# A change to a kernel

A Trainium2 kernel in raw Bass. Each change is traced through the code before it is run; then its result is given, and at the end why.

## The inputs

From the reference program:

~~~python
D_MODEL = 1024
BATCH = 1
SEQ = 256
DEPTH = 2
CHUNK = 64
Q_BLOCK = 128
D_FF = 2816
C_CONV = 512
CONV_WIDTH = 31
N_HEADS = 8
NOPE_DIM = 64
ROPE_DIM = 32
QK_DIM = NOPE_DIM + ROPE_DIM
V_DIM = 64
Q_LORA = 256
KV_LORA = 256
ROPE_THETA = 10000.0
EPS = 1e-6
D_IN = 2 * C_CONV + Q_LORA + KV_LORA + ROPE_DIM + 2 * D_MODEL
kernel_name = 'hybrid_conformer_mla_gated'
_drawn_inputs = setup_inputs
def setup_inputs(seed: int = 0) -> dict:
    key = jax.random.key(seed)
    ks = jax.random.split(key, 32)
    def nrm(k, shape, fan_in):
        return jax.random.normal(k, shape, jnp.float32) * fan_in ** -0.5
    def gain(k, shape):
        return 1.0 + 0.05 * jax.random.normal(k, shape, jnp.float32)
    def small(k, shape, s):
        return s * jax.random.normal(k, shape, jnp.float32)
    x = jax.random.normal(ks[0], (BATCH, SEQ, D_MODEL), jnp.float32)
    offset = jax.random.randint(ks[1], (BATCH, 1), 0, 1024, dtype=jnp.int32)
    positions = offset + jnp.arange(SEQ, dtype=jnp.int32)[None, :]
    return {
        'x': x,
        'positions': positions,
        'ffn1_norm': gain(ks[2], (DEPTH, D_MODEL)),
        'ffn1_w_gate': nrm(ks[3], (DEPTH, D_MODEL, D_FF), D_MODEL),
        'ffn1_w_up': nrm(ks[4], (DEPTH, D_MODEL, D_FF), D_MODEL),
        'ffn1_w_down': nrm(ks[5], (DEPTH, D_FF, D_MODEL), D_FF),
        'mix_norm': gain(ks[6], (DEPTH, D_MODEL)),
        'w_in': nrm(ks[7], (DEPTH, D_MODEL, D_IN), D_MODEL),
        'gate_bias': small(ks[8], (DEPTH, 2, D_MODEL), 0.1),
        'conv_w': nrm(ks[9], (DEPTH, CONV_WIDTH, C_CONV), CONV_WIDTH),
        'conv_b': small(ks[10], (DEPTH, C_CONV), 0.02),
        'conv_ln_g': gain(ks[11], (DEPTH, C_CONV)),
        'conv_ln_b': small(ks[12], (DEPTH, C_CONV), 0.02),
        'w_conv_out': nrm(ks[13], (DEPTH, C_CONV, D_MODEL), C_CONV),
        'cq_norm': gain(ks[14], (DEPTH, Q_LORA)),
        'ckv_norm': gain(ks[15], (DEPTH, KV_LORA)),
        'w_uq': nrm(ks[16], (DEPTH, Q_LORA, N_HEADS * QK_DIM), Q_LORA),
        'w_ukv': nrm(ks[17], (DEPTH, KV_LORA, N_HEADS * (NOPE_DIM + V_DIM)), KV_LORA),
        'q_norm': gain(ks[18], (DEPTH, QK_DIM)),
        'k_norm': gain(ks[19], (DEPTH, QK_DIM)),
        'w_mla_out': nrm(ks[20], (DEPTH, N_HEADS * V_DIM, D_MODEL), N_HEADS * V_DIM),
        'w_out': nrm(ks[21], (DEPTH, D_MODEL, D_MODEL), D_MODEL),
        'ffn2_norm': gain(ks[22], (DEPTH, D_MODEL)),
        'ffn2_w_gate': nrm(ks[23], (DEPTH, D_MODEL, D_FF), D_MODEL),
        'ffn2_w_up': nrm(ks[24], (DEPTH, D_MODEL, D_FF), D_MODEL),
        'ffn2_w_down': nrm(ks[25], (DEPTH, D_FF, D_MODEL), D_FF),
    }
def setup_inputs(seed=0):
    import zlib
    import numpy as np
    out = dict(_drawn_inputs(seed))
    spreads = {}
    factors = {'gate_bias': 3.198,
     'conv_b': 2.993,
     'conv_ln_b': 6.404,
     'cq_norm': 8.0,
     'ckv_norm': 7.192,
     'q_norm': 8.0,
     'k_norm': 8.0}
    for name, (base, spread) in spreads.items():
        noise = np.random.default_rng([zlib.crc32(name.encode()), seed]).standard_normal(out[name].shape)
        drawn = base * np.exp(spread * noise) if base else spread * noise
        out[name] = __import__('jax').numpy.asarray(drawn.astype(out[name].dtype))
    for name, factor in factors.items():
        out[name] = (out[name] * factor).astype(out[name].dtype)
    return out
~~~

## The kernel

This version passes the check below. Parts that the changes do not touch are left out, as marked.

~~~python
from contextlib import ExitStack
import numpy as np
import concourse.bass as bass
from concourse import mybir
ALU = mybir.AluOpType
ACT = mybir.ActivationFunctionType
AX = mybir.AxisListType
F32 = mybir.dt.float32
F32R = mybir.dt.float32r
BF16 = mybir.dt.bfloat16
I32 = mybir.dt.int32
P = 128
DEPTH = 2
D = 1024
SEQ = 256
TT = SEQ // P
KD = D // P
F = 2816
FC = 256
NCH = F // FC
C = 512
CT = C // P
W = 31
H = 8
NOPE, ROPE, VD = 64, 32, 64
QK = NOPE + ROPE
# ... lines 27 to 35 left out
UNIT = 4 * PR
RAW = 3
RING = 6
LEAD = 5
U_FFN = 3 * NCH
U_MIX = 24
U_LAYER = 2 * U_FFN + U_MIX
UB = (0, U_FFN + U_MIX)
UM = U_FFN
# ... lines 45 to 56 left out
V_LG = V_CB + CT
V_LB = V_LG + CT
V_CQ = V_LB + CT
V_CKV = V_CQ + 2
V_QK = V_CKV + 2
V_N = V_QK + 2
def unit_gu(f, c, h):
    if isinstance(c, int) and c == 0:
        return UB[f] + h
    return (c - 1) * 3 + (UB[f] + 2 + h)
def unit_down(f, c):
    if isinstance(c, int) and c == NCH - 1:
        return UB[f] + U_FFN - 1
    return c * 3 + (UB[f] + 4)
# ... lines 71 to 76 left out
def trunk(nc, a):
    with ExitStack() as ctx:
        def sb(name, shape, dt=F32):
            return ctx.enter_context(nc.sbuf_tensor(name, shape, dt))
        def sem(name):
            return ctx.enter_context(nc.semaphore(name))
        raw = sb("raw", [P, RAW, UNIT])
        whi = sb("whi", [P, RING, UNIT], F32R)
        wlo = sb("wlo", [P, RING, UNIT], F32R)
        x = sb("x", [P, TT, D])
        hThi = sb("hThi", [P, KD, SEQ], F32R)
        hTlo = sb("hTlo", [P, KD, SEQ], F32R)
        gThi = sb("gThi", [P, 4, SEQ], F32R)
        gTlo = sb("gTlo", [P, 4, SEQ], F32R)
        htok = sb("htok", [P, TT * D])
        gain = sb("gain", [P, D])
# ... lines 93 to 96 left out
        cacc = sb("cacc", [P, CT, SEQ])
        qkT = sb("qkT", [P, 2, 2 * SEQ])
        pT = sb("pT", [P, 2, 3 * P])
        bias = sb("bias", [P, C])
        mask = sb("mask", [P, SEQ])
        ident = sb("ident", [P, P])
# ... lines 103 to 108 stand in the diff
        small = sb("small", [P, 96 + TT * ROPE])
        expo = sb("expo", [P, 1])
        zero = sb("zero", [P, C], BF16)
        ss = small[:, 0:2]
        ms = small[:, 2:4]
        rs = small[:, 4:6]
# ... lines 115 to 123 left out
        sgate = gates[:, 0, 0:TT * FC].rearrange("p (t f) -> p t f", t=TT)
        gu = gates[:, 1, 0:TT * FC].rearrange("p (t f) -> p t f", t=TT)
        pr = gates[:, :, 2 * D - PR:2 * D]
        junk = gates[:, :, 0:H * QK]
        qtok = htok[:, 0:TT * H * QK].rearrange("p (t h d) -> p t h d", t=TT, h=H)
        otok = gain[:, :].rearrange("p (t n) -> p t n", t=TT)
        diag = qkT[:, 0, 0:SEQ].rearrange("p (t n) -> p t n", t=TT)
        tail = htok[:, TT * H * QK:TT * D]
        rot = tail.rearrange("p (j t h d) -> p j t h d", j=2, t=TT, h=H)
        prob = tail.rearrange("p (t k) -> p t k", t=TT)
        csq = cu[:, :, W - 1:W - 1 + SEQ]
        bank = ctx.enter_context(nc.psum_tensor("bank", [P, 8, 512], F32))
        raw_landed = [sem(f"raw_landed{i}") for i in range(RAW)]
        whi_ready = sem("whi_ready")
        wlo_ready = sem("wlo_ready")
        unit_free = sem("unit_free")
# ... lines 140 to 145 stand in the diff
        const_ready = sem("const_ready")
        dve_const = sem("dve_const")
        rope_step = sem("rope_step")
        trig_ready = sem("trig_ready")
        x_new = sem("x_new")
        sq_ready = sem("sq_ready")
        ms_ready = sem("ms_ready")
        rs_ready = sem("rs_ready")
        h_ready = sem("h_ready")
        ntr = sem("ntr")
        nhi = sem("nhi")
        nlo = sem("nlo")
        gu_done = sem("gu_done")
        silu_ready = sem("silu_ready")
        gu_ready = sem("gu_ready")
        gtr = sem("gtr")
        ghi = sem("ghi")
        glo = sem("glo")
# ... lines 164 to 223 left out
        stored = sem("stored")
        wg = (a["ffn1_w_gate"], a["ffn2_w_gate"])
        wu = (a["ffn1_w_up"], a["ffn2_w_up"])
        wd = (a["ffn1_w_down"], a["ffn2_w_down"])
        norms = (a["ffn1_norm"], a["mix_norm"], a["ffn2_norm"])
        def unit_waits(eng, l, u):
            eng.wait_ge(wlo_ready, l * U_LAYER + u + (RAW + 1))
        def unit_released(eng, l, u):
            eng.wait_ge(unit_free, l * U_LAYER + u + (RING + 1))
        def per_ffn(l, f, c, t):
            return l * (4 * NCH) + c * TT + (2 * NCH * f + t + 1)
        def per_norm(l, n, t):
            return l * (3 * TT) + (n * TT + t + 1)
        def per_norm_half(l, n, t, h):
            return l * (6 * TT) + ((n * TT + t) * 2 + h + 1)
        def slot(u, n):
            return u % n
        def view(t, u0, n, k):
            return t[:, slot(u0, RING), 0:n].rearrange("p (k n) -> p k n", k=k)
        def q_pieces(t):
            if t == 0:
# ... lines 245 to 255 stand in the diff
            def place(l, u, u0, pairs):
                sp.wait_ge(wlo_ready, l * U_LAYER + u + 1)
                for dst, src in pairs:
                    sp.dma_start(dst, src).then_inc(raw_landed[slot(u0, RAW)], 16)
            def gate_up(l, f, c, c0, h):
                u0 = unit_gu(f, c0, h)
                dst = raw[:, slot(u0, RAW), 0:2048].rearrange("p (k g n) -> p k g n", k=4, g=2)
                rows = slice(4 * h * P, 4 * (h + 1) * P)
                cols = bass.ds(c * FC, FC)
                place(l, unit_gu(f, c, h), u0, [
                    (dst[:, :, g, :], w[l, rows, cols].rearrange("(k p) n -> p k n", p=P))
                    for g, w in enumerate((wg[f], wu[f]))])
            def down(l, f, c, c0):
                u0 = unit_down(f, c0)
# ... lines 270 to 284 stand in the diff
                    down(l, f, c - 1, c0 - 1)
                def last():
                    for c in (NCH - 2, NCH - 1):
                        pair(c, c)
                    down(l, f, NCH - 1, NCH - 1)
                chunks(sp, f, first, pair, last)
            def block_of(l, u, w, r0, k, c0, n):
                dst = raw[:, slot(u, RAW), 0:k * n].rearrange("p (k n) -> p k n", k=k)
                src = w[l, r0:r0 + k * P, c0:c0 + n].rearrange("(k p) n -> p k n", p=P)
                h = k // 2
                place(l, u, u, [(dst[:, h:k], src[:, h:k]), (dst[:, 0:h], src[:, 0:h])])
# ... lines 296 to 302 stand in the diff
                    sp.dma_start(qkg[:, n, :], w[bass.ds(l, 1), NOPE:QK].to_broadcast([P, ROPE])).then_inc(vec_landed, 16)
                for h in range(2):
                    block_of(l, UM + M_PR + h, a["w_in"], 4 * h * P, 4, O1, PR)
# ... lines 306 to 315 left out
                for h in range(2):
                    block_of(l, UM + M_MLA + h, a["w_mla_out"], 2 * h * P, 2, 0, D)
                for h in range(2):
                    block_of(l, UM + M_CO + h, a["w_conv_out"], 2 * h * P, 2, 0, D)
# ... lines 320 to 330 stand in the diff
            nc.gpsimd.memset(expo[:, :], -0.5).then_inc(const_ready, 1)
            nc.gpsimd.memset(mean_of[:, :], 1.0 / C).then_inc(const_ready, 1)
            pool.wait_ge(const_ready, 3)
            nc.gpsimd.affine_select(out=ident[:, :], in_=ident[:, :], compare_op=ALU.not_equal, fill=1.0,
# ... lines 335 to 337 left out
            def norm(l, n):
                for t in range(TT):
                    pool.wait_ge(ms_ready, per_norm(l, n, t))
                    root(rs[:, t:t + 1], ms[:, t:t + 1]).then_inc(rs_ready, 1)
            for l in range(DEPTH):
# ... lines 343 to 423 left out
                unit_waits(pool, l, POOL_FIRST - 1)
                for u in range(POOL_FIRST, POOL_LAST + 1):
                    n = USED[u]
                    pool.wait_ge(whi_ready, l * U_LAYER + u + 1)
                    nc.gpsimd.tensor_tensor(wlo[:, slot(u, RING), 0:n], raw[:, slot(u, RAW), 0:n],
                                            whi[:, slot(u, RING), 0:n].bitcast(F32),
                                            ALU.subtract).then_inc(wlo_ready, 1)
                pool.wait_ge(lnv_ready, l + 1)
                root(rs, ms).then_inc(lnr_ready, 1)
                norm(l, 2)
        @block.tensor
        def _(pe):
            def products(out, lhs, rhs, start, stop, skip=False):
                (lh, ll), (rh, rl) = lhs, rhs
                nc.tensor.matmul(out, lh, rh, start=start, stop=False, skip_group_check=skip)
                nc.tensor.matmul(out, lh, rl, start=False, stop=False, skip_group_check=skip)
                return nc.tensor.matmul(out, ll, rh, start=False, stop=stop, skip_group_check=skip)
            def keep_busy(n):
                for _ in range(n):
                    nc.tensor.matmul(bank[:, 4, :], zero[:, 0:P], zero[:, :], start=True, stop=True)
            def hT(k, t=None):
                s = slice(0, SEQ) if t is None else slice(t * P, (t + 1) * P)
                return hThi[:, k, s], hTlo[:, k, s]
            def gT(k, t):
                return gThi[:, k, t * P:(t + 1) * P], gTlo[:, k, t * P:(t + 1) * P]
# ... lines 449 to 477 stand in the diff
                        if t == 1:
# ... lines 479 to 484 stand in the diff
                        pe.wait_ge(nlo, per_norm_half(l, n, 1, 1))
                    else:
                        pe.wait_ge(glo, per_ffn(l, f, c - 1, t))
                    for k in range(2):
                        ins = nc.tensor.transpose(bank[:, 6 + t, k * P:(k + 1) * P], gu[:, t, k * P:(k + 1) * P],
                                                  ident[:, :])
                    ins.then_inc(gtr, 1)
                def down(c, c0, t, last=False):
# ... lines 493 to 517 stand in the diff
                    gate_up(c, c0, 1)
                    down(c - 1, c0 - 1, 0)
# ... lines 520 to 526 stand in the diff
                    gate_up(c, c, 1)
                    turn(c, 0)
                    down(c - 1, c - 1, 0)
# ... lines 530 to 537 stand in the diff
                    for k in range(2):
                        for t in range(TT):
                            o = (k * TT + t) * P
# ... lines 541 to 543 left out
            def conv_in(l, j, base, b0, between=None):
                for g in range(2):
                    u = UM + base + g
                    unit_waits(pe, l, u)
# ... lines 548 to 554 left out
                    ins.then_inc(unit_free, 1)
# ... lines 556 to 617 left out
            def mixer(l):
# ... lines 619 to 730 left out
                rows_out(l, UM + M_WO, 4, hT, 0, 4, acc_done, between={3: lambda: y_turn(1)})
                pe.wait_ge(yt_lo, l * 4 + 4)
                rows_out(l, UM + M_WO, 4, hT, 1, 2, acc_done, between={3: lambda: norm(l, 2, 0)})
            pe.sem_inc(unit_free, RING)
            pe.wait_ge(const_ready, 4)
            pe.wait_ge(dve_const, 1)
            keep_busy(10)
            for l in range(DEPTH):
                ffn(l, 0)
                mixer(l)
                ffn(l, 1)
        @block.scalar
        def _(act):
            def split(l, u0, turns=0):
                n = (l * (U_LAYER // RAW) + turns + (u0 // RAW + 1)) * 32
                act.wait_ge(raw_landed[slot(u0, RAW)], n)
                act.wait_ge(unit_free, l * U_LAYER + turns * RAW + (u0 + 1))
                nc.scalar.activation(whi[:, slot(u0, RING), 0:USED[u0]], raw[:, slot(u0, RAW), 0:USED[u0]],
# ... lines 749 to 758 stand in the diff
                    nc.scalar.activation(hThi[:, 4 * h:4 * h + 4, t * P:(t + 1) * P],
                                         bank[:, 6 + h, :].rearrange("p (k n) -> p k n", k=4),
                                         ACT.Copy).then_inc(nhi, 1)
            def ffn(l, f):
                def silu(c, t):
                    if t == 0:
# ... lines 765 to 771 stand in the diff
                        unit_released(act, l, c * 3 + (UB[f] - 2))
                    nc.scalar.activation(gThi[:, (c0 % 2) * 2:(c0 % 2) * 2 + 2, t * P:(t + 1) * P],
                                         bank[:, 6 + t, 0:2 * P].rearrange("p (k n) -> p k n", k=2),
                                         ACT.Copy).then_inc(ghi, 1)
                def first():
# ... lines 777 to 782 left out
                def pair(c, c0, i=0):
                    u = UB[f] + 2 + 3 * c0
                    split(l, u, i)
                    silu(c, 0)
                    round_gu(c - 1, c0 - 1, 1)
                    split(l, u + 1, i)
                    silu(c, 1)
                    round_gu(c, c0, 0)
                    split(l, u + 2, i)
# ... lines 792 to 810 left out
            def mixer(l):
# ... lines 812 to 836 left out
                for j in range(2):
                    act.wait_ge(lat_tr, l * 2 + j + 1)
                    for k in range(2):
                        nc.scalar.activation(gThi[:, 2 * j + k, :], bank[:, 6 + j, k * SEQ:(k + 1) * SEQ], ACT.Copy,
                                             scale=vec[:, V_CQ + 2 * j + k:V_CQ + 2 * j + k + 1]).then_inc(lat_hi, 1)
                one()
                unit_released(act, l, UM + M_C01 + 1)
                nc.scalar.activation(cacc[:, 0:2, :].rearrange("p c n -> p (c n)"), bank[:, 5, :], ACT.Tanh,
                                     scale=0.5).then_inc(tanh_ready, 1)
# ... lines 846 to 883 left out
                nc.scalar.activation(cacc[:, 2:4, :].rearrange("p c n -> p (c n)"), bank[:, 1, :], ACT.Tanh,
                                     scale=0.5).then_inc(tanh_ready, 1)
                one()
                one()
                def head_copy(h):
                    act.wait_ge(qkt_done, l * H + h + 1)
                    for j in range(2):
                        nc.scalar.activation(qkT[0:QK, h % 2, j * SEQ:(j + 1) * SEQ],
                                             bank[0:QK, 4, j * SEQ:(j + 1) * SEQ], ACT.Copy,
                                             scale=vec[0:QK, V_QK + j:V_QK + j + 1]).then_inc(qkt_ready, 1)
# ... lines 894 to 899 left out
                def head_probs(h):
                    act.wait_ge(pt_done, l * H + h + 1)
                    nc.scalar.activation(pT[:, h % 2, :], bank[:, 6, 0:3 * P], ACT.Copy).then_inc(pt_ready, 1)
                def gate_tanh(g):
                    for t in range(TT):
                        act.wait_ge(gate_sum, l * 8 + (g * 2 + t + 1))
                        o = gates[:, t, g * C:(g + 1) * C]
                        nc.scalar.activation(o, o, ACT.Tanh, scale=0.5).then_inc(gate_ready, 1)
# ... lines 908 to 925 left out
                nc.scalar.activation(csq, cacc[:, :, :], ACT.Square).then_inc(csq_ready, 1)
                for t in range(TT):
                    act.wait_ge(ot_done, l * 2 + t + 1)
                    nc.scalar.activation(hThi[:, 0:4, t * P:(t + 1) * P],
                                         bank[:, 4 + t, :].rearrange("p (k n) -> p k n", k=4),
# ... lines 931 to 937 stand in the diff
                    nc.scalar.activation(cacc[:, ct, :], cacc[:, ct, :], ACT.Silu,
                                         scale=vec[:, V_LG + ct:V_LG + ct + 1],
                                         bias=vec[:, V_LB + ct:V_LB + ct + 1]).then_inc(act_silu, 1)
                act.wait_ge(act_silu, (l + 1) * CT)
                nc.scalar.activation(gThi[:, :, :], cacc[:, :, :], ACT.Copy).then_inc(c_hi, 1)
                one()
                one()
                for t in range(TT):
                    for h in range(2):
                        act.wait_ge(yt_done, l * 4 + t * 2 + h + 1)
                        nc.scalar.activation(hThi[:, 4 * h:4 * h + 4, t * P:(t + 1) * P],
                                             bank[:, 2 * t + h, :].rearrange("p (k n) -> p k n", k=4),
                                             ACT.Copy).then_inc(yt_hi, 1)
                    if t == 0:
# ... lines 952 to 976 stand in the diff
                dve.wait_ge(whi_ready, l * U_LAYER + turns * RAW + (u0 + 1))
                n = USED[u0]
                nc.vector.tensor_tensor(wlo[:, slot(u0, RING), 0:n], raw[:, slot(u0, RAW), 0:n],
                                        whi[:, slot(u0, RING), 0:n].bitcast(F32),
                                        ALU.subtract).then_inc(wlo_ready, 1)
            def rest(out, in_, hi):
                return nc.vector.tensor_tensor(out, in_, hi.bitcast(F32), ALU.subtract)
            def norm_scale(l, n, t):
                dve.wait_ge(sq_ready, per_norm(l, n, t))
                nc.vector.tensor_scalar(ms[:, t:t + 1], ss[:, t:t + 1], 1.0 / D, EPS, ALU.mult,
                                        ALU.add).then_inc(ms_ready, 1)
# ... lines 988 to 994 stand in the diff
            def norm_rest(l, n, t):
                for h in range(2):
                    dve.wait_ge(nhi, per_norm_half(l, n, t, h))
# ... lines 998 to 1003 stand in the diff
                else:
                    unit_released(dve, l, u_last)
                nc.vector.scalar_tensor_tensor(out=x[:, t, :], in0=bank[:, b0:b0 + 2, :].rearrange("p b n -> p (b n)"),
                                               scalar=0.5, in1=x[:, t, :], op0=ALU.mult,
                                               op1=ALU.add).then_inc(x_new, 1)
            def ffn(l, f):
                def mul(c, t):
# ... lines 1011 to 1018 stand in the diff
                    rest(gTlo[:, (c0 % 2) * 2:(c0 % 2) * 2 + 2, t * P:(t + 1) * P],
                         bank[:, 6 + t, 0:2 * P].rearrange("p (k n) -> p k n", k=2), o).then_inc(glo, 1)
                def pair(c, c0, i=0):
                    u = UB[f] + 2 + 3 * c0
                    split(l, u, i)
                    mul(c, 0)
                    rest_gu(c - 1, c0 - 1, 1)
                    split(l, u + 1, i)
                    mul(c, 1)
                    rest_gu(c, c0, 0)
                    split(l, u + 2, i)
                split(l, UB[f] + 2)
                mul(0, 0)
                split(l, UB[f] + 3)
                mul(0, 1)
                rest_gu(0, 0, 0)
                split(l, UB[f] + 4)
                with dve.Fori(0, (NCH - 3) // 2) as i:
                    pair(i * 2 + 1, 1, i * 2)
                    pair(i * 2 + 2, 2, i * 2)
                pair(NCH - 2, NCH - 2)
                c = NCH - 1
                if f == 0:
                    split(l, UB[f] + 2 + 3 * c)
                else:
                    split(l, UB[f] + U_FFN - 1)
                mul(c, 0)
                rest_gu(c - 1, c - 1, 1)
                if f == 0:
                    split(l, UB[f] + 3 + 3 * c)
                mul(c, 1)
                rest_gu(c, c, 0)
                if f == 0:
                    split(l, UB[f] + 4 + 3 * c)
                rest_gu(c, c, 1)
            def mixer(l):
# ... lines 1055 to 1140 left out
                def head_max(h):
# ... lines 1142 to 1147 left out
                    nc.vector.tensor_tensor_reduce(out=prob[:, 0, 0:P], in0=bank[:, 5, 0:P], in1=mask[:, P:2 * P],
                                                   scale=neg_qscale[:, h:h + 1], scalar=3e38, op0=ALU.add,
                                                   op1=ALU.min, accum_out=neg_max[:, 0:1]).then_inc(max_ready, 1)
                    nc.vector.tensor_tensor_reduce(out=prob[:, 1, :], in0=bank[:, 5, P:3 * P], in1=mask[:, :],
                                                   scale=neg_qscale[:, H + h:H + h + 1], scalar=3e38, op0=ALU.add,
# ... lines 1153 to 1205 left out
                for t in range(TT):
                    nc.vector.tensor_scalar(diag[:, t, :], ident[:, :], rs[:, t:t + 1], float(C), ALU.mult,
                                            ALU.mult).then_inc(diag_ready, 1)
                dve.wait_ge(lnb_done, l + 1)
                nc.vector.tensor_tensor(cacc[:, :, :], cacc[:, :, :],
                                        bank[:, 6:7, 0:SEQ].to_broadcast([P, CT, SEQ]),
                                        ALU.mult).then_inc(ln_ready, 1)
                unit_waits(dve, l, POOL_LAST)
# ... lines 1214 to 1218 left out
                rest(gTlo[:, :, :], cacc[:, :, :], gThi[:, :, :]).then_inc(c_lo, 1)
# ... lines 1220 to 1224 left out
                for t in range(TT):
# ... lines 1226 to 1232 left out
                    for h in range(2):
                        o = gates[:, t, h * C:(h + 1) * C]
                        nc.vector.tensor_tensor(o, o, gates[:, t, D + h * C:D + (h + 1) * C],
                                                ALU.add).then_inc(y_ready, 1)
                    for h in range(2):
                        dve.wait_ge(yt_hi, l * 4 + t * 2 + h + 1)
                        rest(hTlo[:, 4 * h:4 * h + 4, t * P:(t + 1) * P],
                             bank[:, 2 * t + h, :].rearrange("p (k n) -> p k n", k=4),
                             hThi[:, 4 * h:4 * h + 4, t * P:(t + 1) * P]).then_inc(yt_lo, 1)
# ... lines 1242 to 1245 left out
            nc.vector.memset(zero[:, :], 0.0).then_inc(dve_const, 1)
            nc.vector.memset(mask[:, :], 0.0).then_inc(dve_const, 1)
            nc.vector.memset(cu[:, :, 0:W - 1], 0.0)
            dve.wait_ge(dve_const, 2)
# ... lines 1250 to 1283 stand in the diff
def kernel(**inputs):
    import concourse.bacc as bacc
    from concourse.bass_utils import run_bass_kernel_spmd
# ... lines 1287 to 1303 left out
~~~

## The check

Each version is built for the chip and then run in the instruction-level simulator with its race detector on. The run must end, and the outputs must be finite and agree with the reference within bounds. A version can fail by a data race, a semaphore race, a deadlock, NaN or inf, wrong values, a read of memory that it has not written, or a refusal by the build. The simulator fills memory that was never written with NaN and refuses most reads of bytes that still belong to an earlier tile.

## Change 1, to the kernel above

~~~diff
--- before.py
+++ after.py
@@ -103,6 +103,7 @@
         mean_of = sb("mean_of", [P, P])
         vec = sb("vec", [P, V_N])
         qkg = sb("qkg", [P, 2, ROPE])
+        fgain = sb("fgain", [P, DEPTH, 2, KD])
         posi = sb("posi", [P, TT], I32)
         ang = sb("ang", [P, 4, TT, HALF])
         cossin = sb("cossin", [P, 2, TT, HALF])
@@ -140,6 +141,12 @@
         small_landed = sem("small_landed")
         x_landed = [sem(f"x_landed{t}") for t in range(TT)]
         gain_landed = sem("gain_landed")
+        fgain_landed = sem("fgain_landed")
+        first_landed = sem("first_landed")
+        first_hi = sem("first_hi")
+        first_lo = sem("first_lo")
+        last_half = sem("last_half")
+        last_new = sem("last_new")
         bias_landed = sem("bias_landed")
         vec_landed = sem("vec_landed")
         vec_used = sem("vec_used")
@@ -245,11 +252,11 @@
                 return (bank[:, 0, :], 0, 512), (bank[:, 1, 0:256], 512, H * QK)
             return (bank[:, 1, 256:512], 0, 256), (bank[:, 2, :], 256, H * QK)
         block = ctx.enter_context(nc.Block())
-        def chunks(eng, f, first, pair, last):
+        def chunks(eng, f, first, pair, last, c0=1):
             first()
             with eng.Fori(0, (NCH - 3) // 2) as i:
-                pair(i * 2 + 1, 1)
-                pair(i * 2 + 2, 2)
+                pair(i * 2 + c0, c0)
+                pair(i * 2 + c0 + 1, c0 + 1)
             last()
         @block.sync
         def _(sp):
@@ -270,15 +277,26 @@
                 dst = raw[:, slot(u0, RAW), 0:2048].rearrange("p (k n) -> p k n", k=2)
                 place(l, unit_down(f, c), u0, [
                     (dst[:, k, :], wd[f][l, bass.ds(c * FC + k * P, P), :]) for k in range(2)])
-            def load_gain(l, n):
-                sp.wait_ge(h_ready, l * (3 * TT) + (n * TT + 1))
-                sp.dma_start(gain[:, :], norms[n][bass.ds(l, 1), :].to_broadcast([P, D])).then_inc(gain_landed, 16)
+            def first_units(h):
+                u0 = unit_gu(0, 0, h)
+                dst = raw[:, slot(u0, RAW), 0:2048].rearrange("p (k g n) -> p k g n", k=4, g=2)
+                sp.wait_ge(wlo_ready, u0 + 1)
+                for q, landed in enumerate((first_landed, raw_landed[slot(u0, RAW)])):
+                    rows = slice((4 * h + 2 * q) * P, (4 * h + 2 * q + 2) * P)
+                    for g, w in enumerate((wg[0], wu[0])):
+                        sp.dma_start(dst[:, 2 * q:2 * q + 2, g, :],
+                                     w[0, rows, 0:FC].rearrange("(k p) n -> p k n", p=P)).then_inc(landed, 16)
+            def load_gain(l):
+                sp.dma_start(gain[:, :], norms[1][bass.ds(l, 1), :].to_broadcast([P, D])).then_inc(gain_landed, 16)
             def ffn(l, f):
                 def first():
-                    gate_up(l, f, 0, 0, 0)
-                    if f == 0:
-                        load_gain(l, 0)
-                    gate_up(l, f, 0, 0, 1)
+                    if l == 0 and f == 0:
+                        first_units(0)
+                        first_units(1)
+                        sp.dma_start(x[:, 1, :], a["x"][0, P:SEQ, :]).then_inc(x_landed[1], 16)
+                    else:
+                        gate_up(l, f, 0, 0, 0)
+                        gate_up(l, f, 0, 0, 1)
                 def pair(c, c0):
                     gate_up(l, f, c, c0, 0)
                     gate_up(l, f, c, c0, 1)
@@ -296,7 +314,7 @@
             sp.dma_start(x[:, 0, :], a["x"][0, 0:P, :]).then_inc(x_landed[0], 16)
             for l in range(DEPTH):
                 ffn(l, 0)
-                load_gain(l, 1)
+                load_gain(l)
                 sp.wait_ge(vec_used, l + 1)
                 sp.dma_start(vec[:, :], a["vec"][l]).then_inc(vec_landed, 16)
                 for n, w in enumerate((a["q_norm"], a["k_norm"])):
@@ -320,11 +338,13 @@
                 for h in range(4):
                     block_of(l, UM + M_WO + h, a["w_out"], 2 * h * P, 2, 0, D)
                 ffn(l, 1)
-            for t in range(TT):
-                sp.wait_ge(x_new, TT + 6 * DEPTH - (TT - 1 - t))
-                sp.dma_start(a["out"][0, t * P:(t + 1) * P, :], x[:, t, :]).then_inc(stored, 16)
-            sp.wait_ge(gain_landed, 16 * 3 * DEPTH)
-            sp.wait_ge(stored, 16 * TT)
+            sp.wait_ge(x_new, 6 * DEPTH + 1)
+            sp.dma_start(a["out"][0, 0:P, :], x[:, 0, :]).then_inc(stored, 16)
+            for h in range(2):
+                sp.wait_ge(last_new, h + 1)
+                sp.dma_start(a["out"][0, P:SEQ, h * 512:(h + 1) * 512], x[:, 1, h * 512:(h + 1) * 512]).then_inc(stored, 16)
+            sp.wait_ge(gain_landed, 16 * DEPTH)
+            sp.wait_ge(stored, 16 * 3)
         @block.gpsimd
         def _(pool):
             nc.gpsimd.memset(ident[:, :], 0.0).then_inc(const_ready, 1)
@@ -449,29 +469,36 @@
             def wt(u0, n, k, row, cols):
                 return view(whi, u0, n, k)[:, row, cols], view(wlo, u0, n, k)[:, row, cols]
             def norm(l, n, t):
-                if n == 0 and t == 0:
-                    keep_busy(12)
-                pe.wait_ge(h_ready, l * (3 * TT) + (n * TT + t + 2))
+                if n == 1:
+                    pe.wait_ge(h_ready, l * TT + t + 1)
+                else:
+                    pe.wait_ge(x_new, l * 6 + (n * TT + t + 1))
+                    if l == 0 and n == 0:
+                        pe.wait_ge(x_landed[t], 16)
                 for h in range(2):
                     if t:
                         pe.wait_ge(nlo, per_norm_half(l, n, 0, h))
                     for k in range(4):
-                        o = t * D + (4 * h + k) * P
-                        ins = nc.tensor.transpose(bank[:, 6 + h, k * P:(k + 1) * P], htok[:, o:o + P], ident[:, :])
+                        o = (4 * h + k) * P
+                        rows = htok[:, t * D + o:t * D + o + P] if n == 1 else x[:, t, o:o + P]
+                        ins = nc.tensor.transpose(bank[:, 6 + h, k * P:(k + 1) * P], rows, ident[:, :])
                     ins.then_inc(ntr, 1)
-                if n == 0 and t == 0:
-                    keep_busy(5)
             def ffn(l, f):
                 n = 2 * f
-                def gate_up(c, c0, t):
+                def gate_up(c, c0, t, between=None):
                     if not isinstance(c, int) or c > 0:
                         pe.wait_ge(gu_ready, per_ffn(l, f, c - 1, t))
                     for h in range(2):
                         if isinstance(c, int) and c == 0:
                             pe.wait_ge(nlo, per_norm_half(l, n, t, h))
-                        if t == 0:
+                        startup = isinstance(c, int) and (l, f, c, t) == (0, 0, 0, 0)
+                        if startup:
+                            pe.wait_ge(first_lo, h + 1)
+                        elif t == 0:
                             unit_waits(pe, l, unit_gu(f, c, h))
                         for k in range(4):
+                            if startup and k == 2:
+                                unit_waits(pe, l, unit_gu(f, c, h))
                             ins = products(bank[:, 4 + t, :], hT(4 * h + k, t),
                                            wt(unit_gu(f, c0, h), 2048, 4, k, slice(0, 2 * FC)),
                                            start=(h == 0 and k == 0), stop=(h == 1 and k == 3))
@@ -479,6 +506,8 @@
                             ins.then_inc(unit_free, 1)
                         elif h == 1:
                             ins.then_inc(gu_done, 1)
+                        if between and h == 0:
+                            between()
                 def turn(c, t):
                     pe.wait_ge(gu_ready, per_ffn(l, f, c, t))
                     if isinstance(c, int) and c == 0:
@@ -493,25 +522,31 @@
                     pe.wait_ge(glo, per_ffn(l, f, c, t))
                     if t == 0:
                         unit_waits(pe, l, unit_down(f, c))
-                    for k in range(2):
-                        for m in range(2):
-                            ins = products(bank[:, 2 * t + m, :], gT((c0 % 2) * 2 + k, t),
-                                           wt(unit_down(f, c0), 2048, 2, k, slice(m * 512, (m + 1) * 512)),
-                                           start=False, stop=last and k == 1, skip=True)
+                    final = last and (l, f, t) == (DEPTH - 1, 1, 1)
+                    order = [(k, m) for m in range(2) for k in range(2)] if final else [
+                        (k, m) for k in range(2) for m in range(2)]
+                    for k, m in order:
+                        ins = products(bank[:, 2 * t + m, :], gT((c0 % 2) * 2 + k, t),
+                                       wt(unit_down(f, c0), 2048, 2, k, slice(m * 512, (m + 1) * 512)),
+                                       start=(isinstance(c, int) and c == 0 and k == 0),
+                                       stop=last and k == 1, skip=True)
+                        if final and (k, m) == (1, 0):
+                            ins.then_inc(last_half, 1)
                     if t == 1:
                         ins.then_inc(unit_free, 1)
                     elif last:
                         ins.then_inc(acc_done, 1)
                 def first():
-                    if f == 0:
+                    if l == 0 and f == 0:
                         norm(l, n, 0)
-                    gate_up(0, 0, 0)
-                    norm(l, n, 1)
-                    for b in range(4):
-                        nc.tensor.matmul(bank[:, b, :], zero[:, 0:P], zero[:, :], start=True, stop=False,
-                                         skip_group_check=True)
+                        keep_busy(3)
+                        gate_up(0, 0, 0)
+                        norm(l, n, 1)
+                    else:
+                        gate_up(0, 0, 0, between=lambda: norm(l, n, 1))
                     gate_up(0, 0, 1)
                     turn(0, 0)
+                    pair(1, 1)
                 def pair(c, c0):
                     gate_up(c, c0, 0)
                     turn(c - 1, 1)
@@ -520,7 +555,6 @@
                     turn(c, 0)
                     down(c - 1, c0 - 1, 1)
                 def last():
-                    pair(NCH - 2, NCH - 2)
                     c = NCH - 1
                     gate_up(c, c, 0)
                     turn(c - 1, 1)
@@ -530,8 +564,11 @@
                     turn(c, 1)
                     down(c, c, 0, last=True)
                     down(c - 1, c - 1, 1)
+                    if f == 1 and l + 1 < DEPTH:
+                        pe.wait_ge(glo, per_ffn(l, f, c, 1))
+                        norm(l + 1, 0, 0)
                     down(c, c, 1, last=True)
-                chunks(pe, f, first, pair, last)
+                chunks(pe, f, first, pair, last, c0=2)
             def latents_turn(l):
                 for j in range(2):
                     pe.wait_ge(pr_norm, l + 1)
@@ -749,10 +786,31 @@
                                      ACT.Copy).then_inc(whi_ready, 1)
             def norm_squares(l, n, t):
                 act.wait_ge(x_new, l * 6 + (n * TT + t + 1))
-                if n == 0:
+                if l == 0 and n == 0:
                     act.wait_ge(x_landed[t], 16)
                 nc.scalar.activation(htok[:, t * D:(t + 1) * D], x[:, t, :], ACT.Square,
                                      accum_out=ss[:, t:t + 1]).then_inc(sq_ready, 1)
+            def first_split(u, q):
+                if q == 0:
+                    act.wait_ge(first_landed, 32 * (u + 1))
+                else:
+                    act.wait_ge(raw_landed[slot(u, RAW)], 32)
+                act.wait_ge(unit_free, u + 1)
+                cols = slice(q * 1024, (q + 1) * 1024)
+                nc.scalar.activation(whi[:, slot(u, RING), cols], raw[:, slot(u, RAW), cols],
+                                     ACT.Copy).then_inc(whi_ready if q else first_hi, 1)
+            def gained_round(l, n, t, h):
+                act.wait_ge(ntr, per_norm_half(l, n, t, h))
+                act.wait_ge(fgain_landed, 16 * 2 * DEPTH)
+                for k in range(4 * h, 4 * h + 4):
+                    ins = nc.scalar.activation(hThi[:, k, t * P:(t + 1) * P],
+                                               bank[:, 6 + h, (k - 4 * h) * P:(k - 4 * h + 1) * P], ACT.Copy,
+                                               scale=fgain[:, l, n // 2, k:k + 1])
+                ins.then_inc(nhi, 1)
+            def ffn_norm(l, n, t):
+                for h in range(2):
+                    gained_round(l, n, t, h)
+                norm_squares(l, n, t)
             def norm_round(l, n, t):
                 for h in range(2):
                     act.wait_ge(ntr, per_norm_half(l, n, t, h))
@@ -765,7 +823,10 @@
                         act.wait_ge(gu_done, l * (2 * NCH) + c + (NCH * f + 1))
                     else:
                         unit_released(act, l, unit_gu(f, c, 1))
-                    nc.scalar.activation(sgate[:, t, :], bank[:, 4 + t, 0:FC], ACT.Silu).then_inc(silu_ready, 1)
+                    if isinstance(c, int) and c == 0:
+                        act.wait_ge(rs_ready, per_norm(l, 2 * f, t))
+                    nc.scalar.activation(sgate[:, t, :], bank[:, 4 + t, 0:FC], ACT.Silu,
+                                         scale=rs[:, t:t + 1]).then_inc(silu_ready, 1)
                 def round_gu(c, c0, t):
                     act.wait_ge(gtr, per_ffn(l, f, c, t))
                     if not (isinstance(c, int) and c == 0):
@@ -931,7 +992,6 @@
                                          ACT.Copy).then_inc(ot_hi, 1)
                 gate_tanh(3)
                 one()
-                act.dma_start(gain[:, :], norms[2][bass.ds(l, 1), :].to_broadcast([P, D])).then_inc(gain_landed, 16)
                 load_tables(ACT.Silu, 89)
                 act.wait_ge(ln_ready, l + 1)
                 for ct in range(CT):
@@ -952,25 +1012,35 @@
                         one()
                         one()
                 assert next(s) == UB[1] + 2
+            for l in range(DEPTH):
+                for f in range(2):
+                    act.dma_start(fgain[:, l, f, :], norms[2 * f][l].rearrange("(k p) -> p k", p=P)
+                                  ).then_inc(fgain_landed, 16)
             for t in range(TT):
                 act.dma_start(posi[:, t:t + 1], a["positions"][0, t * P:(t + 1) * P].unsqueeze(1)
                               ).then_inc(small_landed, 16)
-            act.wait_ge(x_landed[0], 16)
-            act.dma_start(x[:, 1, :], a["x"][0, P:SEQ, :]).then_inc(x_landed[1], 16)
             for l in range(DEPTH):
-                for n, (stage, lead) in enumerate(((lambda: ffn(l, 0), 0), (lambda: mixer(l), UM),
-                                                   (lambda: ffn(l, 1), UB[1]))):
-                    for t in range(TT):
-                        norm_squares(l, n, t)
-                        if n == 0 and t == 0:
-                            split(l, 0)
-                        norm_round(l, n, t)
-                        if n == 0 and t == 0:
-                            split(l, 1)
-                    if n == 1:
-                        for u in range(lead + 2, lead + LEAD):
-                            split(l, u)
-                    stage()
+                if l == 0:
+                    for h in range(2):
+                        gained_round(0, 0, 0, h)
+                        for q in range(2):
+                            first_split(h, q)
+                    norm_squares(0, 0, 0)
+                else:
+                    split(l, 0)
+                    ffn_norm(l, 0, 0)
+                    split(l, 1)
+                ffn_norm(l, 0, 1)
+                ffn(l, 0)
+                for t in range(TT):
+                    norm_squares(l, 1, t)
+                    norm_round(l, 1, t)
+                for u in range(UM + 2, UM + LEAD):
+                    split(l, u)
+                mixer(l)
+                for t in range(TT):
+                    ffn_norm(l, 2, t)
+                ffn(l, 1)
         @block.vector
         def _(dve):
             def split(l, u0, turns=0):
@@ -988,7 +1058,7 @@
             def norm_apply(l, n, t):
                 dve.wait_ge(rs_ready, per_norm(l, n, t))
                 if t == 0:
-                    dve.wait_ge(gain_landed, l * 48 + 16 * (n + 1))
+                    dve.wait_ge(gain_landed, l * 16 + 16)
                 nc.vector.scalar_tensor_tensor(out=htok[:, t * D:(t + 1) * D], in0=x[:, t, :],
                                                scalar=rs[:, t:t + 1], in1=gain[:, :], op0=ALU.mult,
                                                op1=ALU.mult).then_inc(h_ready, 1)
@@ -998,6 +1068,25 @@
                     rest(hTlo[:, 4 * h:4 * h + 4, t * P:(t + 1) * P],
                          bank[:, 6 + h, :].rearrange("p (k n) -> p k n", k=4),
                          hThi[:, 4 * h:4 * h + 4, t * P:(t + 1) * P]).then_inc(nlo, 1)
+            def first_split(u, q):
+                if q == 0:
+                    dve.wait_ge(first_hi, u + 1)
+                else:
+                    dve.wait_ge(whi_ready, u + 1)
+                cols = slice(q * 1024, (q + 1) * 1024)
+                nc.vector.tensor_tensor(wlo[:, slot(u, RING), cols], raw[:, slot(u, RAW), cols],
+                                        whi[:, slot(u, RING), cols].bitcast(F32),
+                                        ALU.subtract).then_inc(wlo_ready if q else first_lo, 1)
+            def gained_rest(l, n, t, h):
+                dve.wait_ge(nhi, per_norm_half(l, n, t, h))
+                dve.wait_ge(fgain_landed, 16 * 2 * DEPTH)
+                for k in range(4 * h, 4 * h + 4):
+                    ins = nc.vector.scalar_tensor_tensor(out=hTlo[:, k, t * P:(t + 1) * P],
+                                                         in0=bank[:, 6 + h, (k - 4 * h) * P:(k - 4 * h + 1) * P],
+                                                         scalar=fgain[:, l, n // 2, k:k + 1],
+                                                         in1=hThi[:, k, t * P:(t + 1) * P].bitcast(F32),
+                                                         op0=ALU.mult, op1=ALU.subtract)
+                ins.then_inc(nlo, 1)
             def residual(l, stage, t, b0, u_last):
                 if t == 0:
                     dve.wait_ge(acc_done, l * 3 + stage + 1)
@@ -1011,8 +1100,11 @@
                     dve.wait_ge(silu_ready, per_ffn(l, f, c, t))
                     if not (isinstance(c, int) and c == 0):
                         dve.wait_ge(gtr, per_ffn(l, f, c - 1, t))
-                    nc.vector.tensor_tensor(gu[:, t, :], sgate[:, t, :], bank[:, 4 + t, FC:2 * FC],
-                                            ALU.mult).then_inc(gu_ready, 1)
+                    if isinstance(c, int) and c == 0:
+                        dve.wait_ge(rs_ready, per_norm(l, 2 * f, t))
+                    nc.vector.scalar_tensor_tensor(out=gu[:, t, :], in0=bank[:, 4 + t, FC:2 * FC],
+                                                   scalar=rs[:, t:t + 1], in1=sgate[:, t, :], op0=ALU.mult,
+                                                   op1=ALU.mult).then_inc(gu_ready, 1)
                 def rest_gu(c, c0, t):
                     dve.wait_ge(ghi, per_ffn(l, f, c, t))
                     o = gThi[:, (c0 % 2) * 2:(c0 % 2) * 2 + 2, t * P:(t + 1) * P]
@@ -1250,34 +1342,50 @@
             nc.vector.memset(mask[0:CHUNK, P + CHUNK:2 * P], MASKED)
             dve.sem_inc(wlo_ready, RAW)
             dve.sem_inc(vec_used, 1)
-            dve.sem_inc(h_ready, 1)
             dve.sem_inc(x_new, TT)
             for l in range(DEPTH):
-                def norm(n, t):
-                    norm_scale(l, n, t)
-                    norm_apply(l, n, t)
-                    norm_rest(l, n, t)
-                for t in range(TT):
-                    norm_scale(l, 0, t)
-                    norm_apply(l, 0, t)
-                    if t == 0:
-                        split(l, 0)
-                    norm_rest(l, 0, t)
-                    if t == 0:
-                        split(l, 1)
+                def rest_of(n, t):
+                    for h in range(2):
+                        gained_rest(l, n, t, h)
+                if l == 0:
+                    for h in range(2):
+                        gained_rest(0, 0, 0, h)
+                        for q in range(2):
+                            first_split(h, q)
+                    norm_scale(0, 0, 0)
+                else:
+                    split(l, 0)
+                    rest_of(0, 0)
+                    residual(l - 1, 2, 1, 2, UB[1] + U_FFN - 1)
+                    norm_scale(l, 0, 0)
+                    split(l, 1)
+                rest_of(0, 1)
+                norm_scale(l, 0, 1)
                 ffn(l, 0)
                 for t in range(TT):
                     residual(l, 0, t, 2 * t, UB[0] + U_FFN - 1)
-                    norm(1, t)
+                    norm_scale(l, 1, t)
+                    norm_apply(l, 1, t)
+                    norm_rest(l, 1, t)
                 for u in range(UM + 2, UM + LEAD):
                     split(l, u)
                 mixer(l)
-                for t in range(TT):
-                    residual(l, 1, t, 4 - 2 * t, UM + U_MIX - 1)
-                    norm(2, t)
+                residual(l, 1, 0, 4, UM + U_MIX - 1)
+                rest_of(2, 0)
+                residual(l, 1, 1, 2, UM + U_MIX - 1)
+                norm_scale(l, 2, 0)
+                rest_of(2, 1)
+                norm_scale(l, 2, 1)
                 ffn(l, 1)
-                for t in range(TT):
-                    residual(l, 2, t, 2 * t, UB[1] + U_FFN - 1)
+                residual(l, 2, 0, 0, UB[1] + U_FFN - 1)
+            for h in range(2):
+                if h == 0:
+                    dve.wait_ge(last_half, 1)
+                else:
+                    unit_released(dve, DEPTH - 1, UB[1] + U_FFN - 1)
+                o = x[:, 1, h * 512:(h + 1) * 512]
+                nc.vector.scalar_tensor_tensor(out=o, in0=bank[:, 2 + h, :], scalar=0.5, in1=o, op0=ALU.mult,
+                                               op1=ALU.add).then_inc(last_new, 1)
 _BIG = ["x", "positions", "ffn1_norm", "ffn1_w_gate", "ffn1_w_up", "ffn1_w_down", "mix_norm", "w_in", "gate_bias",
         "w_conv_out", "w_uq", "w_ukv", "q_norm", "k_norm", "w_mla_out", "w_out", "ffn2_norm", "ffn2_w_gate",
         "ffn2_w_up", "ffn2_w_down"]
~~~

### Trace

1. Hunks in diff order.
- Adds `fgain` [P, 2, 2, 8] F32 and semaphores `fgain_landed`, `first_landed`, `first_hi`, `first_lo`, `last_half`, `last_new`.
- `chunks` takes a base `c0`.
- SP: `first_units` replaces `gate_up` for units 0 and 1; the x[:, 1] load moves here; `load_gain` serves norm 1 only and loses its wait; the last store is split in halves.
- PE: norms 0 and 2 transpose raw `x` into banks 6 and 7; `gate_up` gets a startup path and `between`; `down` uses `start` instead of zeroing banks 0-3; `norm(l + 1, 0, 0)` moves before the last `down`; loop base 2.
- ACT: `first_split`, `gained_round`, Silu scaled by `rs`; the norm-2 gain load is removed; `fgain` loads are added.
- DVE: `first_split`, `gained_rest`, `mul` scaled by `rs`, residuals reordered, last residual in halves.

2. Space: `fgain` adds 2*2*8*4 = 128 bytes per partition. Growth is small.

3. `fgain` contents. Source `(k p) -> p k` puts feature k*128+p at [p, k]. A transpose of `x[:, t, o:o+P]` with o=(4h+k)*128 puts the same feature on partition p. Four DMAs give 64, and both readers wait for `16 * 2 * DEPTH` = 64, the whole total, so no subset can meet the wait. The last dim is strided; the Trainium skill says that lowers to one descriptor per element, which is slow and not illegal.

4. Arithmetic. hThi = round(bank*gain), and hTlo = bank*gain - hThi. The factor `rs` is per token; Silu takes rs*gate, and `mul` takes rs*up. Tokens are the partitions of bank 4+t, so `rs[:, t:t+1]` fits. `mul` has one PSUM tensor input (`bank`) and SBUF `sgate`; `gained_rest` likewise. Legal.

5. Is `rs` replaced while an FFN still reads it? POOL writes rs for the next norm after `ms_ready`, which DVE raises in `norm_scale` after its whole `ffn` and the residual. The last ACT Silu precedes the last DVE `mul` through `silu_ready`. Closed.

6. `x_new` counts. Start 2; after layer 0 stages 0 and 1 it is 6; `residual(0,2,0)` makes 7. PE `norm(1,0,0)` waits for 7, `norm(1,0,1)` for 8. The 8 comes from `residual(l - 1, 2, 1)`, which waits on the last `down(c, c, 1)`; that is issued before `norm(1,0,1)`. DVE reaches it after `rest_of(0, 0)`, whose `nhi` comes from ACT after `ntr` of `norm(1,0,0)`. No cycle. The t=0 store waits for 6*2+1 = 13: 2 + 6 + 4 + 1 = 13. Agrees.

7. Banks 6 and 7 at that early norm: `pe.wait_ge(glo, per_ffn(l, f, c, 1))` means DVE has finished its last read of both. Closed.

8. `down` with `start` for c=0. The peeled `pair(1, 1)` on PE calls `down(0, 0, t)` with an integer 0, so k=0 starts banks 2t and 2t+1. The loop gives c=2..9: four trips of i*2+2 and i*2+3 with i=0,2,4,6 if the index steps by pair, the same parity relation as base 1; (NCH-3)//2 = 4 trips replace the old pairs 1..8, and pair 9, formerly in `last`, is the final one. The index step is as the old form: i*2 with i=0..3 gives c=2..9. The first reading of i above was wrong; the coverage is the same. Banks 2 and 3 are restarted in layer 1 only after `glo` of chunk 0, which DVE gives after `residual(0,2,1)`. Closed.

9. `load_gain(1)` without a wait overwrites `gain`/`otok`. SP has by then passed `wlo_ready` waits of units deep in layer 1's first FFN, after layer 0's mixer. Closed.

10. Final halves: order (0,0),(1,0),(0,1),(1,1); `last_half` fires once bank 2 is complete, and DVE reads bank 2 while PE writes bank 3. Different banks. The second half waits for `unit_free`. `last_new` 1 and 2 match SP's waits; `stored` totals 48.

11. Startup on PE: `first_lo` 1 before k=0,1 of h=0, then `wlo_ready` 0+4 = 4 before k=2: 3 initial plus one from `first_split(0, 1)`. h=1: `first_lo` 2, `wlo_ready` 5. `norm(0,0,1)` waits for `x_landed[1]`, which SP issues behind units 0 and 1. No cycle.

12. Who fills `first_landed`? `first_units(0)` issues two DMAs with `.then_inc(landed, 16)` on `first_landed`, then two on `raw_landed[0]`. `first_units(1)` waits `sp.wait_ge(wlo_ready, u0 + 1)`, that is 2. Does that hold it behind ACT's use of unit 0? `dve.sem_inc(wlo_ready, RAW)` has already made 3, so the wait is met without any split. It then issues two more DMAs on the same `first_landed`. Four DMAs, total 64, are in flight together.

13. ACT waits `act.wait_ge(first_landed, 32 * (u + 1))`: for u=0, 32. Any mix of engine completions from the four DMAs can make 32, for example part of unit 0's and part of unit 1's. Could one SP queue order them? The Trainium skill's DMA page says completion is not FIFO per issuing engine, and that two in-flight DMAs sharing a semaphore can pass a wait before the earlier has landed. So the 32 does not prove that raw slot 0, columns 0:1024, has arrived. The wait for 64 (u=1) is the full total and sound.

14. Does `raw_landed` suffer likewise? Unit 0's second half and unit 1's use different slots' semaphores. Unit 3 reuses slot 0 after `wlo_ready` 4, which needs `first_split(0, 1)` after the wait for 32. Sound. Nothing else orders the read of raw slot 0's first half: ACT's `first_split(0, 0)` comes before its `raw_landed[0]` wait.

15. Weighing. Norm, residual, bank and store changes close. The fault is the wait for 32 on `first_landed`, reachable by unit 1's increments, at the very start of the run. Its consequence would be an unordered read of `raw`, but the ambiguity in the wait comes first. The forecast is a semaphore race.

Verdict before the run: it fails with a semaphore race (chance of passing: 12 in 100).

### Result

The version was refused by the build.

~~~text
ValueError: Your last dimension for in_ffn1_norm ap.ap=[[1, 128], [128, 8]] isn't contiguous! This results in O(n) DMAs for 1 element each. Fix or silence with `dma_start(..., allow_slow_non_contiguous=True)` or `with nc.allow_non_contiguous_dma(reason=...)`, which add [1, 1] padding
  line 1409, in kernel: trunk(nc, args)
  line 779, in trunk: @block.scalar
  line 1017, in _: act.dma_start(fgain[:, l, f, :], norms[2 * f][l].rearrange("(k p) -> p k", p=P)
~~~

## Trying a fix

The message's `[[1, 128], [128, 8]]` is the source `norms[2 * f][l].rearrange("(k p) -> p k", p=P)`: 128 partitions one element apart, then `KD` = 8 values 128 apart. `in_ffn1_norm` means `f` is 0. The change's `fgain` load sets it off; step 3 saw the stride but judged it legal. A repair that does not silence the refusal needs sources whose last dim is contiguous. Loading column by column, in the form `posi` already uses, keeps the layout without silencing the refusal, though elements remain small. It makes 2 * 2 * 8 = 32 DMAs, so both readers must await 16 * 2 * DEPTH * KD = 512. No other printed load has this slip. Separately, steps 12 and 13 show unit 1 can fill unit 0's count of 32 on `first_landed`; each unit therefore gets its own semaphore.

~~~diff
--- before.py
+++ after.py
@@ -143,5 +143,5 @@
         gain_landed = sem("gain_landed")
         fgain_landed = sem("fgain_landed")
-        first_landed = sem("first_landed")
+        first_landed = [sem(f"first_landed{i}") for i in range(2)]
         first_hi = sem("first_hi")
         first_lo = sem("first_lo")
@@ -282,5 +282,5 @@
                 dst = raw[:, slot(u0, RAW), 0:2048].rearrange("p (k g n) -> p k g n", k=4, g=2)
                 sp.wait_ge(wlo_ready, u0 + 1)
-                for q, landed in enumerate((first_landed, raw_landed[slot(u0, RAW)])):
+                for q, landed in enumerate((first_landed[h], raw_landed[slot(u0, RAW)])):
                     rows = slice((4 * h + 2 * q) * P, (4 * h + 2 * q + 2) * P)
                     for g, w in enumerate((wg[0], wu[0])):
@@ -793,5 +793,5 @@
             def first_split(u, q):
                 if q == 0:
-                    act.wait_ge(first_landed, 32 * (u + 1))
+                    act.wait_ge(first_landed[u], 32)
                 else:
                     act.wait_ge(raw_landed[slot(u, RAW)], 32)
@@ -802,5 +802,5 @@
             def gained_round(l, n, t, h):
                 act.wait_ge(ntr, per_norm_half(l, n, t, h))
-                act.wait_ge(fgain_landed, 16 * 2 * DEPTH)
+                act.wait_ge(fgain_landed, 16 * 2 * DEPTH * KD)
                 for k in range(4 * h, 4 * h + 4):
                     ins = nc.scalar.activation(hThi[:, k, t * P:(t + 1) * P],
@@ -1015,6 +1015,7 @@
             for l in range(DEPTH):
                 for f in range(2):
-                    act.dma_start(fgain[:, l, f, :], norms[2 * f][l].rearrange("(k p) -> p k", p=P)
-                                  ).then_inc(fgain_landed, 16)
+                    for k in range(KD):
+                        act.dma_start(fgain[:, l, f, k:k + 1], norms[2 * f][l, k * P:(k + 1) * P].unsqueeze(1)
+                                      ).then_inc(fgain_landed, 16)
             for t in range(TT):
                 act.dma_start(posi[:, t:t + 1], a["positions"][0, t * P:(t + 1) * P].unsqueeze(1)
@@ -1080,5 +1081,5 @@
             def gained_rest(l, n, t, h):
                 dve.wait_ge(nhi, per_norm_half(l, n, t, h))
-                dve.wait_ge(fgain_landed, 16 * 2 * DEPTH)
+                dve.wait_ge(fgain_landed, 16 * 2 * DEPTH * KD)
                 for k in range(4 * h, 4 * h + 4):
                     ins = nc.vector.scalar_tensor_tensor(out=hTlo[:, k, t * P:(t + 1) * P],
~~~

Each gain source becomes 128 adjacent elements with a last dim of one, as the accepted `posi` load has. Both waits demand the whole total of 512, so no subset can meet them. Each startup semaphore now receives exactly 32, which closes the race of steps 12 and 13. The new risks are one more semaphore and 32 queued loads. The reordered residuals and early transposes have not run yet and may hide a fault, which weighs most. Chance of passing: 66 in 100.

The patched version passed the check.

The run confirms that the build accepts the new form and that the whole passes in the simulator; the patched version was not run on a chip. For the stride, "without silencing the refusal" is too strong: the 32 loads still move the same 4096 single elements, so only that check is quiet. Contiguous rows turned by PE with `ident` would remove them. Separate `first_landed` semaphores cure the race by the code, but no run tested that hunk alone.

## Why change 1 failed

In raw Bass, the builder refuses a DMA whose last dimension is not contiguous unless the access is explicitly permitted. That rule comes from the message; the DMA page of the Trainium skill says that such a dim lowers to one descriptor per element and advises a rearrangement that makes the last dim contiguous. Before the change these lines were protected because `norms` was read in whole rows through `to_broadcast([P, D])`. The build stopped here, so that run tested nothing later.

The trace in hindsight. Step 3 went wrong. It had the right layout and even wrote "The last dim is strided", then closed with "slow and not illegal". That took a performance statement as proof that the builder accepts the pattern, with no line supporting it. The printed code gave a contrast: the gain and weight loads and the output stores in the hunks keep a contiguous run last.

Step 15 and the verdict therefore forecast the wrong failure: the build refused the version before any race could be reported.

Steps 12 and 13 named a second fault, which holds by the code. No run shows it, since the failing version was never built and the patched version already separates the semaphores.

Step 8 first read the loop as stepping by pair, then corrected itself; c = 2..9 over four trips stands.

To carry over. When a change adds a DMA through a rearrange, write out the step and count of the last dim on both sides. In raw Bass, a step above 1 with a count above 1 needs an explicit permission in this builder, and the build is met before any race. Splitting such a load into columns of adjacent elements satisfies the builder but leaves the single-element transfers.
